# A change to a kernel

A Trainium2 kernel in raw Bass. Each change is traced through the code before it is run; then its result is given, and at the end why.

## The inputs

From the reference program:

~~~python
D_MODEL = 1024
BATCH = 1
SEQ = 256
DEPTH = 1
GRID_W = 64
CTX_LEN = 256
FNET_DIM = 512
FNET_GROUPS = 4
FNET_GROUP_DIM = FNET_DIM // FNET_GROUPS
HG_DIM = 512
HG_HEADS = 4
HG_HEAD_DIM = HG_DIM // HG_HEADS
HG_CHUNK = 16
D_FF = 2816
CONV_K = 3
N_MOD = 6
EPS = 1e-6
OFF_FNET = 0
OFF_Q = OFF_FNET + FNET_DIM
OFF_FF = OFF_Q + HG_DIM
OFF_FB = OFF_FF + HG_DIM
OFF_I = OFF_FB + HG_DIM
OFF_G = OFF_I + HG_DIM
OFF_GA = OFF_G + HG_DIM
OFF_GB = OFF_GA + D_MODEL
IN_DIM = OFF_GB + D_MODEL
CHUNK = 64
N_PREV_CHUNKS = 8
BAND = N_PREV_CHUNKS + 1
D_MIX = D_MODEL
HEAD_DIM = 64
ATTN_WIDTH = D_MIX // 2
N_ATTN_HEADS = ATTN_WIDTH // HEAD_DIM
CONV_WIDTH = D_MIX // 4
POOL_WIDTH = D_MIX - ATTN_WIDTH - CONV_WIDTH
POOL_WINDOWS = (2, 4, 8, 16)
N_POOL_GROUPS = len(POOL_WINDOWS)
POOL_GROUP = POOL_WIDTH // N_POOL_GROUPS
REL_CLIP = 128
D_IN = 3 * ATTN_WIDTH + 3 * CONV_WIDTH + POOL_WIDTH
D_FF_2 = 4 * D_MODEL
NEG_INF = -1e30
_drawn_inputs = setup_inputs
def setup_inputs(seed=0):
    out = dict(first_inputs(seed))
    for name, value in second_inputs(seed + 1).items():
        if name != "x":
            out[name + "_2"] = value
    return out
def setup_inputs(seed=0):
    import zlib
    import numpy as np
    out = dict(_drawn_inputs(seed))
    spreads = {}
    factors = {'ctx': 8.0,
     'c_ctx': 8.0,
     'hg_lb': 8.0,
     'hg_onorm_g': 4.155,
     'ffn_conv_b': 7.899,
     'q_norm_g_2': 8.0,
     'k_norm_g_2': 8.0,
     'rel_bias_2': 6.403}
    for name, (base, spread) in spreads.items():
        noise = np.random.default_rng([zlib.crc32(name.encode()), seed]).standard_normal(out[name].shape)
        drawn = base * np.exp(spread * noise) if base else spread * noise
        out[name] = jnp.asarray(drawn.astype(out[name].dtype))
    for name, factor in factors.items():
        out[name] = (out[name] * factor).astype(out[name].dtype)
    return out
~~~

## The kernel

This version passes the check below. Parts that the changes do not touch are left out, as marked.

~~~python
import numpy as np
import concourse.bass as bass
from concourse import mybir
F32 = mybir.dt.float32
F32R = mybir.dt.float32r
U8 = mybir.dt.uint8
ALU = mybir.AluOpType
ACT = mybir.ActivationFunctionType
AX = mybir.AxisListType
P = 128
T = 256
D = 1024
KT = D // P
# ... lines 14 to 36 left out
def chunk_plan():
# ... lines 38 to 47 left out
    for i in range(22):
        plan.append(("ffn_up", i, 2048))
# ... lines 50 to 62 left out
def weight_tables():
    plan = chunk_plan()
    place = {(name, i): n for n, (name, i, _) in enumerate(plan)}
    split = [(name, i) for name, i, _ in plan if name not in ("ada_p", "ada_hi")]
    turn = {key: q for q, key in enumerate(split)}
    by_pool, by_dve, both = [], [], []
# ... lines 69 to 76 left out
                 if by[q]] for q in range(len(split))]
    return plan, place, split, turn, by_pool, by_dve, both, lo_marks
def product_tables(split):
    ends, groups, claimed, emptied = {}, 0, {}, []
    for name, i in split:
        n = {"w_a": 2, "w_b": 2}.get(name, 1)
        if name == "w_in" and 2 <= i < 8 or (name, i) in (("w_out", 3), ("w_out_2", 3)):
            n = 2
        if (name, i) in (("ffn_down", 10), ("w_mlp2", 15)):
            n = 4
        groups += n
        ends[name, i] = groups
        if name == "w_in":
            e = ([("q_done", i + 1)] if i < 2 else [("f_sig", 2 * i - 3), ("f_sig", 2 * i - 2)] if i < 6 else
                 [("v_done", 2 * i - 11), ("v_done", 2 * i - 10)] if i < 8 else [("fu_done", i - 7)] if i < 10 else
                 [("sg_done", i - 9)] if i < 12 else [("ga_done", i - 11)] if i < 16 else [("gb_done", i - 15)])
        elif name in ("w_a", "w_b"):
            e = [(f"gate_{name[2]}", 2 * i + 1), (f"gate_{name[2]}", 2 * i + 2)]
        elif name in ("w_out", "w_out_2"):
            x = "x1" if name == "w_out" else "x3"
            e = [(x, 2 * i + 2)] if i < 3 else [(x, 7), (x, 8)]
        elif name == "ffn_up":
            e = [("conv", 16 * i + 16)]
        elif name == "w_in_2":
            e = [("proj", i + 1)] if i < 4 else [("val_2", 2 * i - 6)] if i < 6 else [("proj", i - 1)]
        elif name == "w_mlp1":
            e = [("relu", i + 1)]
        else:
            e = []
        claimed[name, i] = len(emptied)
        emptied += e
    return ends, claimed, emptied
MISC = [(f"c{n}", "c_silu", n + 1) for n in range(4)]
MISC += [("ada0", "shift_row", 1), ("colx", "rms_in", 1), ("ada1", "shift_row", 2), ("mod0", "mod", 3),
         ("mod1", "mod", 6), ("ada2", "shift_row", 3), ("ada3", "shift_row", 4), ("mod2", "mod", 9),
         ("mod3", "mod", 12), ("colc", "rms_in", 2), ("rowc", "h1_mul", 16)]
MISC += [(f"ctx_t{n}", "ktt", n + 1) for n in range(4)] + [(f"diag{n}", "diag_out", n + 1) for n in range(2)]
MISC += [(f"lev{n}", "lev_out", n + 1) for n in range(4)] + [(f"state{n}", "st_done", n + 1) for n in range(2)]
MISC += [(f"lev{n}", "lev_out", n + 1) for n in (4, 5)] + [(f"dft1{n}", "t1_done", 2 * n + 2) for n in range(2)]
MISC += [(f"lev{n}", "lev_out", n + 1) for n in range(6, 14)]
MISC += [(f"dft2{n}", "yf_fold", 2 * n + 2) for n in range(2)] + [(f"wide{n}", "wide_out", n + 1) for n in range(2)]
MISC += [(f"out{n}", "on_done", n + 1) for n in range(2)] + [("rdo_col", "rdo_rms", 1)]
MISC += [(f"rdo_row{n}", "rdo_gain", 2 * n + 2) for n in range(2)] + [("col1", "rms_x", 1)]
MISC2 = [("rows2", "rr_done", 2), ("qkc0", "qk_rms", 1), ("qkc1", "qk_rms", 2), ("qkc2", "qk_rms", 3),
         ("kn0", "k_norm", 1), ("qkc3", "qk_rms", 4), ("kn1", "k_norm", 2)]
MISC2 += [(f"sc{n}", "score", (4, 6, 8, 12, 14, 16)[n]) for n in range(6)]
MISC2 += [(f"pt{n}", "pt_done", n + 1) for n in range(6)] + [("pool", "pool_out", 2)]
MISC2 += [(f"av{n}", "mix_lo", n + 3) for n in range(2)] + [("col3", "rms_x", 2), ("rows3", "rr_done", 3)]
def misc_tables():
    where, before = {}, {}
    last = {}
    for n, (name, sem, value) in enumerate(MISC, 1):
        b = 3 + n % 5
        where[name], before[name] = b, last.get(b)
# ... lines 131 to 137 stand in the diff
        where[name], before[name] = b, last[b]
        last[b] = (sem, value)
    return where, before, acc1, [last[b] for b in (4, 5, 6, 7)]
SEMS = """vec_in c_in cctx_in ident_in x_in ctx_in raw0 raw1 raw2 raw3 ada_s0 ada_s1 ada_s2 ada_s3 ada_p0 ada_p1 ada_p2 stores
ones_set c2_silu lb_step lb_exp c_spread c_silu ada_dot ada_col shift_row shift_t mod sq_in sum_x sum_c col_in
rms_in rstd_in row_in h1_mul h1_hi h1_lo w_hi lo_pool lo_dve gemm q_done masks_set f_sig f_gate v_done xs_edge
one_minus scan k_ctx qf ks ctx_t ktt diag diag_out k_merged lev lev_out kf bp state_mm st_done dft1 t1_done
t1_mirror dft2 yf_even yf_fold yf_hi yf_lo wide wide_out o_mm on_done on_sq rdo_col rdo_rms rdo_rstd rdo_row
rdo_gain rdo_norm yh_hi yh_lo fu_done sg_done ga_done gb_done gate_a gate_b merged mg_hi mg_lo side mods x1 sq1
sq1_sum h2_mul h2_hi h2_lo mid conv silu gate a_hi a_lo x2 h3_hi sq2 h3_lo col2 rstd2 rms2 rr_done proj qk_sq qk_col
qk_rms qk_rstd k_row k_norm val_2 score_mm score row_max exp exp_rstd prob pt_mm pt_done x_norm pool_step pool_mm
pool_out conv_2 mix_hi mix_lo av x3 sq3 h4_hi h4_lo sq3_sum relu square f_hi f_lo tables_in late_in col_x rms_x
rstd_x row_x""".split()
def build(nc, io):
    s = {n: nc.alloc_semaphore(n) for n in SEMS}
    plan, place, split, turn, by_pool, by_dve, both, lo_marks = weight_tables()
    ends, claimed, emptied = product_tables(split)
    misc_bank, misc_free, acc1_free, acc2_free = misc_tables()
    starts = {split[q]: (ends[split[q - 1]] if q else 0) for q in range(len(split))}
    start = 16512
    cursor = [start]
    def put(name, shape, dt, offset):
        return nc.alloc_sbuf_tensor_at(name, shape, dt, offset=offset)
    def keep(name, shape, dt=F32):
        size = int(np.prod(shape[1:])) * (1 if dt == U8 else 4)
        t = put(name, shape, dt, cursor[0])
        cursor[0] += (size + 31) // 32 * 32
        return t
    raw = [keep(f"raw{i}", [P, CH]) for i in range(NRAW)]
    whi = [keep(f"whi{i}", [P, CH], F32R) for i in range(NHI)]
    wlo = [keep(f"wlo{i}", [P, CH], F32R) for i in range(NHI)]
    XR = keep("XR", [P, KT, T])
    con = keep("con", [P, NC])
    masks = keep("masks", [P, len(LEVELS), P], U8)
    vec = keep("vec", [P, NV])
    CB = keep("CB", [P, D])
    RC = keep("RC", [P, 64])
    ones = keep("ones", [P, T])
    eps = keep("eps", [P, 1])
    C2 = keep("C2", [P, KT, 2])
    MOD = keep("MOD", [P, 16, 2])
    warmed = keep("warmed", [P, 1])
    A1 = keep("A1", [P, KT, 2])
    MODX = keep("MODX", [P, 32])
    A2 = keep("A2", [P, KT])
    LBE = keep("LBE", [P, 8])
    LBM = keep("LBM", [P, 4])
    LB = keep("LB", [P, 4])
    LB1 = keep("LB1", [P, 4])
    MX = keep("MX", [P, 16])
    SM = keep("SM", [P, 16])
    RR = keep("RR", [P, T])
    RR1 = keep("RR1", [P, T])
    GG = keep("GG", [P, KT])
    G2 = keep("G2", [P, KT, 2])
    base = cursor[0]
    def area(name, shape, kb, dt=F32):
        return put(name, shape, dt, base + int(kb * 1024))
# ... lines 196 to 202 left out
    bank = [nc.alloc_psum_tensor(f"bank{i}", [P, 512], F32) for i in range(8)]
    def product(name, i, j=0):
        return bank[(claimed[name, i] + j + 1) % 3]
# ... lines 206 to 209 left out
    def two(ap):
        return ap.rearrange("p (a t) -> p a t", a=2)
    CX = area("CX", [P, KT, T], 32)
    MASKF = area("MASKF", [P, len(LEVELS), P], 40)
    CBX = area("CBX", [P, D], 44)
    def at(t):
        return (start + [*raw, *whi, *wlo].index(t) * CH * 4 - base) / 1024
    ada_buf = {}
    for name, i, kb in (("ada_s", 0, at(whi[1])), ("ada_p", 0, at(wlo[1])), ("ada_s", 1, 64), ("ada_p", 1, 88),
                        ("ada_s", 2, 56), ("ada_p", 2, at(whi[2])), ("ada_s", 3, at(wlo[2]))):
        ada_buf[name, i] = area(f"{name}{i}", [P, CH], kb)
    ada_buf["ada_p", 3] = raw[0]
    CROW = area("CROW", [1, 2 * D], at(wlo[0]))
    MR = area("MR", [2, 4, 2 * P], 96)
    HN = area("HN", [P, 2, KT, T], 72)
    H1h = area("H1h", [P, 2, KT, T], 0, F32R)
    H1l = area("H1l", [P, 2, KT, T], 16, F32R)
    SPARE = [area(f"SPARE{i}", [P, D], 48 + 4 * i) for i in range(2)]
    F = area("F", [P, 2, 2, NH, T], 32)
    K = area("K", [P, 2, 2, NH, T], 48)
    Q = area("Q", [P, NH, T], 96)
    XS = area("XS", [P, 2, NH, T], 72)
    FU = area("FU", [P, NH, T], 76)
    SG = area("SG", [P, NH, T], 88)
    GA = area("GA", [P, 2 * NH, T], 8)
    GB = area("GB", [P, 2 * NH, T], 24)
    QFP = area("QF", [P, 2 * (NH * T + P)], 40)
    QF = QFP[:, 0:2 * NH * T].rearrange("p (d a t) -> p d a t", d=2, a=NH)
    QB = {h: QFP[:, 0:2 * (NH * T + h)].rearrange("p (two x) -> p two x", two=2) for h in LEVELS}
    KM = area("KM", [P, NH, T], 96)
    A = area("A", [P, 2, NH, T], 56)
    VX = area("VX", [P, 2, NH, P], 68)
    KS = area("KS", [P, NH, T], 72)
    KTT = area("KTT", [P, 2, 2, NH, P], 80)
    VC = area("VC", [P, 2, NH, P], 88)
    ST = area("ST", [P, 2, NH, P], 92)
    T1 = area("T1", [P, 2, NH, T], 80)
    YFh = area("YFh", [P, NH, T], 72, F32R)
    YFl = area("YFl", [P, NH, T], 76, F32R)
    YF = area("YF", [P, NH, T], 64)
    SQo = area("SQo", [P, NH, T], 80)
    RSo = area("RSo", [P, NH, T], 84)
    ON = area("ON", [P, NH, T], 64)
    YHh = area("YHh", [P, NH, T], 48, F32R)
    YHl = area("YHl", [P, NH, T], 52, F32R)
    MGh = area("MGh", [P, KT, T], 0, F32R)
    MGl = area("MGl", [P, KT, T], 16, F32R)
    SQ1 = area("SQ1", [P, KT, T], 48)
    TMP1 = area("TMP1", [P, KT, T], 40)
    H2h = area("H2h", [P, KT, T], 24, F32R)
    H2l = area("H2l", [P, KT, T], 32, F32R)
    BI = area("BI", [P, 8, 384], 72)
    PW = area("PW", [P, 2, P], 96)
    NA = 8
# ... lines 264 to 271 stand in the diff
    PP = area("PP", [P, 20, T], 0)
    SQq = [area(f"SQq{i}", [P, 2, T], 20 + 2 * i) for i in range(2)]
    PT = area("PT", [P, 3, 8, P], 56)
    VV = area("VV", [P, 2, NH, P], 68)
    SCR = area("SCR", [P, 8 * 384], 84)
    SX = [SCR[:, 0:8 * P].rearrange("p (h s) -> p h s", h=8), SCR[:, 8 * P:8 * 384].rearrange("p (h s) -> p h s", h=8)]
    MXh = area("MXh", [P, KT, T], 40, F32R)
    MXl = area("MXl", [P, KT, T], 48, F32R)
    Z = area("Z", [P, 2, T], 72)
    YC = area("YC", [P, 2, T], 74)
    M2 = area("M2", [P, 2, T], 76)
    M4 = area("M4", [P, 2, T], 78)
    M8 = area("M8", [P, T], 80)
    M16 = area("M16", [P, T], 81)
    PM = area("PM", [P, 2, T], 82)
    UP = area("UP", [P, 2, T], 97)
    SQ3 = area("SQ3", [P, KT, T], 72)
    H4h = area("H4h", [P, KT, T], 8, F32R)
    H4l = area("H4l", [P, KT, T], 16, F32R)
    NF = 8
    FH = area("FH", [P, NF, T], 24, F32R)
    FL = area("FL", [P, NF, T], 32, F32R)
    FR = [area(f"FR{i}", [P, 2, T], 88 + 2 * i) for i in range(2)]
    FQ = [area(f"FQ{i}", [P, 2, T], 92 + 2 * i) for i in range(2)]
    dft_l = c("dft_l").rearrange("p (t s n) -> p t s n", t=2, s=2)
    cw = v("conv_w").rearrange("p (f w) -> p f w", w=9)
    cw2 = v("conv_w_2").rearrange("p (f w) -> p f w", w=3)
    lbr = v("hg_lb").rearrange("p (r h) -> p r h", r=2)
    LBE2 = LBE[:, :].rearrange("p (r h) -> p r h", r=2)
    taps = [(dr, dc) for dr in (0, -1, 1) for dc in (0, -1, 1) if (dr, dc) != (0, 0)]
    H = P // 2
    def gates(d, head):
        return F[:, :, 1 - d, head, :]
    fx = F[:, 0, :, :, :].rearrange("p d a t -> p (d a t)")
    fall = F[:, :, :, :, :].rearrange("p x d a t -> p (x d a t)")
    kall = K[:, :, :, :, :].rearrange("p x d a t -> p (x d a t)")
    NT = NH * T
    def query_halves(h):
        q = QFP[:, 0:2 * (NT + h)].rearrange("p (two x) -> p two x", two=2)[:, :, 0:NT]
        return q.rearrange("p two (b z) -> p two b z", z=2 * h)[:, :, :, 0:h]
    def query_gates(h):
        return fx[:, h:2 * NT - h].rearrange("p (two x) -> p two x", two=2)[:, :, 0::2 * h]
    def key_halves(h):
        k = kall[:, 0:2 * (NT + h)].rearrange("p (two x) -> p two x", two=2)[:, :, 0:NT]
        return k.rearrange("p two (b z) -> p two b z", z=2 * h)[:, :, :, 0:h]
    def key_gates(h):
        return fall[:, 0:2 * (NT + h)].rearrange("p (two x) -> p two x", two=2)[:, ::-1, 0:NT:2 * h]
    def halves(ap, h):
        return ap.rearrange("p (b two h) -> p b two h", two=2, h=h)
    def weight_free(e, q):
        if q == 0:
            e.wait_ge(s["c_spread"], 4)
        elif q == 1:
            e.wait_ge(s["ada_dot"], 4)
# ... lines 326 to 330 left out
    def low_part(e, q, sem, cols):
# ... lines 332 to 335 left out
        for a in range(cols.start, cols.stop, step):
            part = slice(a, a + step)
            m = e.tensor_tensor(wlo[q % NHI][:, part], raw[place[split[q]] % NRAW][:, part],
                                whi[q % NHI][:, part].bitcast(F32), ALU.subtract)
        m.then_inc(s[sem], 1)
    def sync(e):
        def load(n):
            name, i, _ = plan[n]
            if n >= NRAW:
# ... lines 345 to 349 left out
                else:
                    for who, value in lo_marks[turn[gone]]:
# ... lines 352 to 372 left out
        for n in range(8, len(plan)):
            if n == place["ffn_up", 2] + 5:
# ... lines 375 to 382 left out
    def gpsimd(e):
# ... lines 384 to 390 left out
        for m, n in enumerate((4, 2, 1)):
# ... lines 392 to 403 left out
    def scalar(e):
        done = [0]
        def high(upto):
            while done[0] <= min(upto, len(split) - 1):
                q = done[0]
                done[0] += 1
                n = place[split[q]]
                weight_free(e, q)
                e.wait_ge(s[f"raw{n % NRAW}"], 16 * (n // NRAW + 1))
                e.activation(whi[q % NHI][:, :], raw[n % NRAW][:, :], ACT.Copy).then_inc(s["w_hi"], 1)
        def warm(func):
            e.activation(warmed[:, 0:1], eps[:, 0:1], func)
        def root(b, n, width, where, sem):
            e.activation(RC[:, where:where + n], bank[b][:, 0:n], ACT.Sqrt, bias=eps[:, 0:1],
# ... lines 418 to 422 left out
        e.activation(C2[:, :, :], v("c2").rearrange("p (k j) -> p k j", j=2), ACT.Silu).then_inc(s["c2_silu"], 1)
        e.wait_ge(s["lb_step"], 2)
        e.activation(LBE[:, :], LBE[:, :], ACT.Exp).then_inc(s["lb_exp"], 1)
        for n in range(4):
            row = CBX if n // 2 else CB
            e.wait_ge(s["c_spread"], n + 1)
            e.activation(row[:, n % 2 * 512:n % 2 * 512 + 512], bank[misc_bank[f"c{n}"]][:, :],
                         ACT.Silu).then_inc(s["c_silu"], 1)
# ... lines 431 to 434 left out
        def shift_copy(i):
            e.wait_ge(s["ada_col"], i + 1)
            e.activation(MR[:, i, :], bank[misc_bank[f"ada{i}"]][0:2, 0:2 * P], ACT.Copy).then_inc(s["shift_row"], 1)
# ... lines 438 to 447 left out
        high(0)
# ... lines 449 to 451 left out
        high(1)
# ... lines 453 to 455 left out
        high(2)
# ... lines 457 to 461 left out
        def merge_keys(li):
# ... lines 463 to 469 left out
            e.activation(halves(flat(KM[:, :, :]), h).rearrange("p b two z -> p two b z"), key_halves(h),
                         ACT.Copy).then_inc(s["k_merged"], 1)
        project_evict("w_in", 0, flat(Q[:, 0:2, :]), ACT.Silu, "q_done")
        input_high(1, range(0, 4))
        project_evict("w_in", 1, flat(Q[:, 2:4, :]), ACT.Silu, "q_done")
        input_high(1, range(4, 8))
        high(3)
        for i in range(2, 20):
            high(i + 2)
# ... lines 479 to 488 left out
            elif i < 8:
                two_ = slice(2 * (i - 6), 2 * (i - 6) + 2)
                for j, dst in enumerate((VC, VX)):
                    e.wait_ge(s["gemm"], starts["w_in", i] + j + 1)
                    e.activation(dst[:, :, two_, :],
                                 product("w_in", i, j)[:, :].rearrange("p (t f c) -> p t f c", t=2, f=2),
                                 ACT.Copy).then_inc(s["v_done"], 1)
            elif i < 10:
                e.wait_ge(s["k_ctx"], 8)
                project_evict("w_in", i, flat(FU[:, 2 * (i - 8):2 * (i - 8) + 2, :]), ACT.Copy, "fu_done")
            elif i < 12:
                e.wait_ge(s["state_mm"], 2)
                project_evict("w_in", i, flat(SG[:, 2 * (i - 10):2 * (i - 10) + 2, :]), ACT.Silu, "sg_done")
# ... lines 502 to 505 left out
            if i == 6:
                for n in range(4):
                    e.wait_ge(s["ctx_t"], n + 1)
                    e.activation(flat(KTT[:, n // 2, n % 2, :, :]), bank[misc_bank[f"ctx_t{n}"]][:, :],
                                 ACT.Copy).then_inc(s["ktt"], 1)
                for t in range(2):
                    e.wait_ge(s["diag"], t + 1)
                    e.activation(A[:, t, :, t * P:(t + 1) * P],
                                 bank[misc_bank[f"diag{t}"]][:, :].rearrange("p (h t) -> p h t", h=NH),
                                 ACT.Copy).then_inc(s["diag_out"], 1)
                merge_keys(0)
            if i == 9:
                for d in range(2):
                    e.wait_ge(s["state_mm"], d + 1)
                    e.activation(flat(ST[:, d, :, :]), bank[misc_bank[f"state{d}"]][:, :],
                                 ACT.Copy).then_inc(s["st_done"], 1)
            if i == 10:
                for t in range(2):
                    src = bank[misc_bank[f"dft1{t}"]][:, :].rearrange("p (g n) -> p g n", g=NH)
                    e.wait_ge(s["dft1"], t + 1)
                    e.activation(T1[:, t, :, 0:H + 1], src[:, :, 0:H + 1], ACT.Copy).then_inc(s["t1_done"], 1)
                    e.activation(T1[:, t, :, P + 1:P + H], src[:, :, H + 1:P], ACT.Copy).then_inc(s["t1_done"], 1)
            if 7 <= i < 13:
                merge_keys(i - 6)
            if i == 14:
                for gp in range(2):
                    y = YF[:, 2 * gp:2 * gp + 2, :]
                    e.wait_ge(s["dft2"], gp + 1)
                    e.activation(y[:, :, 0:P + 1], two(bank[misc_bank[f"dft2{gp}"]][:, :])[:, :, 0:P + 1],
                                 ACT.Copy).then_inc(s["yf_even"], 1)
                    e.wait_ge(s["yf_fold"], 2 * gp + 2)
                    e.activation(YFh[:, 2 * gp:2 * gp + 2, :], y, ACT.Copy).then_inc(s["yf_hi"], 1)
                for d in range(2):
                    ts = slice(P, T) if d == 0 else slice(0, P)
                    e.wait_ge(s["wide"], d + 1)
                    e.activation(A[:, d, :, ts], bank[misc_bank[f"wide{d}"]][:, :].rearrange("p (h t) -> p h t", h=NH),
                                 ACT.Copy).then_inc(s["wide_out"], 1)
            if i == 15:
                e.wait_ge(s["yf_lo"], 2)
                for hp in range(2):
                    e.wait_ge(s["o_mm"], hp + 1)
                    e.activation(flat(ON[:, 2 * hp:2 * hp + 2, :]), bank[misc_bank[f"out{hp}"]][:, :],
                                 ACT.Copy).then_inc(s["on_done"], 1)
                    e.wait_ge(s["on_done"], hp + 1)
                    e.activation(SQo[:, 2 * hp:2 * hp + 2, :], ON[:, 2 * hp:2 * hp + 2, :],
                                 ACT.Square).then_inc(s["on_sq"], 1)
            if i == 16:
                e.wait_ge(s["rdo_col"], 1)
                root(misc_bank["rdo_col"], 8, P, 8, "rdo_rms")
            if i == 17:
                for hp in range(2):
                    e.wait_ge(s["rdo_norm"], hp + 1)
                    e.activation(YHh[:, 2 * hp:2 * hp + 2, :], ON[:, 2 * hp:2 * hp + 2, :],
                                 ACT.Copy).then_inc(s["yh_hi"], 1)
        high(turn["w_b", 1])
        for i in range(2):
            high(turn["w_b", i] + 2)
            for n in (2 * i, 2 * i + 1):
                e.wait_ge(s["merged"], n + 1)
                e.activation(MGh[:, 2 * n:2 * n + 2, :], GA[:, 2 * n:2 * n + 2, :], ACT.Copy).then_inc(s["mg_hi"], 1)
        warm(ACT.Sqrt)
        for i in range(4):
            high(turn["w_out", i] + 2)
            for f, n in ([(2 * i, 2)] if i < 3 else [(6, 1), (7, 1)]):
                e.wait_ge(s["x1"], f + n)
                e.activation(SQ1[:, f:f + n, :], XR[:, f:f + n, :], ACT.Square).then_inc(s["sq1"], 1)
        e.wait_ge(s["col_x"], 1)
        root(misc_bank["col1"], 2, D, 0, "rms_x")
        warm(ACT.Silu)
        for k in range(KT):
            e.wait_ge(s["h2_mul"], k + 1)
            e.activation(H2h[:, k, :], TMP1[:, k, :], ACT.Identity, bias=MODX[:, 8 + k:9 + k]).then_inc(s["h2_hi"], 1)
        def gated_high(i):
# ... lines 579 to 585 stand in the diff
                b = product("ffn_up", i)
                e.wait_ge(s["gemm"], ends["ffn_up", i])
                if i >= 4:
                    e.wait_ge(s["gate"], i - 3)
                for j in range(2):
# ... lines 591 to 602 stand in the diff
                high(turn["ffn_down", (i - 5) // 2] + 2)
        high(turn["ffn_down", 10] + 2)
        e.wait_ge(s["mods"], 4)
        for i in range(4):
            e.wait_ge(s["x2"], 2 * i + 2)
            for k in (2 * i, 2 * i + 1):
                e.activation(H3h[:, k, :], XR[:, k, :], ACT.Identity, scale=GG[:, k:k + 1]).then_inc(s["h3_hi"], 1)
            e.activation(SQ2[:, 2 * i:2 * i + 2, :], XR[:, 2 * i:2 * i + 2, :], ACT.Square).then_inc(s["sq2"], 1)
        def qk_squares(i):
            e.wait_ge(s["proj"], i + 1)
            if i >= 2:
                e.wait_ge(s["qk_col"], i - 1)
            e.activation(SQq[i % 2][:, :, :], PP[:, 2 * i:2 * i + 2, :], ACT.Square).then_inc(s["qk_sq"], 1)
        def qk_root(i):
            e.wait_ge(s["qk_col"], i + 1)
            root(misc_bank[f"qkc{i}"], 8, 64, 16 + 8 * i, "qk_rms")
        high(turn["w_in_2", 0] + 2)
        e.wait_ge(s["rstd2"], 3)
        e.activation(RC[:, 0:4], RC[:, 0:4], ACT.Sqrt).then_inc(s["rms2"], 1)
        high(turn["w_in_2", 1] + 2)
        e.wait_ge(s["row_x"], 2)
        b = bank[misc_bank["rows2"]]
        e.activation(RR1[:, :], b[:, T:2 * T], ACT.Copy).then_inc(s["rr_done"], 1)
        e.activation(RR[:, :], b[:, 0:T], ACT.Copy).then_inc(s["rr_done"], 1)
        qk_squares(0)
        qk_squares(1)
        qk_root(0)
        high(turn["w_in_2", 2] + 2)
        qk_squares(2)
        qk_root(1)
        high(turn["w_in_2", 3] + 2)
        qk_squares(3)
        qk_root(2)
        high(turn["w_in_2", 4] + 2)
        qk_root(3)
        high(turn["w_in_2", 6] + 2)
        def exponents(g):
            for t in range(2):
                e.wait_ge(s["row_max"], 2 * g + 2)
                for n in range(4 * g, 4 * g + 4):
                    at_ = 8 * g + 4 * t + n % 4
                    e.activation(SX[t][:, n, :], SX[t][:, n, :], ACT.Exp, bias=MX[:, 8 * t + n:8 * t + n + 1],
                                 accum_out=SM[:, at_:at_ + 1]).then_inc(s["exp"], 1)
        def turn_probabilities(g):
            for n in range(3):
                e.wait_ge(s["pt_mm"], 3 * g + n + 1)
                e.activation(PT[:, n, 4 * g:4 * g + 4, :].rearrange("p a b -> p (a b)"),
                             bank[misc_bank[f"pt{3 * g + n}"]][:, :], ACT.Copy).then_inc(s["pt_done"], 1)
        exponents(0)
        high(turn["w_in_2", 7] + 2)
        exponents(1)
        high(turn["w_in_2", 8] + 2)
        turn_probabilities(0)
        high(turn["w_in_2", 9] + 2)
        turn_probabilities(1)
        e.wait_ge(s["pool_out"], 2)
        e.activation(MXh[:, 6:8, :], UP[:, :, :], ACT.Copy).then_inc(s["mix_hi"], 1)
        e.wait_ge(s["conv_2"], 8)
        e.activation(MXh[:, 4:6, :], YC[:, :, :], ACT.Copy).then_inc(s["mix_hi"], 1)
        for tp in range(2):
            e.wait_ge(s["av"], tp + 1)
            e.activation(MXh[:, 2 * tp:2 * tp + 2, :], two(bank[misc_bank[f"av{tp}"]][:, :]),
                         ACT.Copy).then_inc(s["mix_hi"], 1)
        warm(ACT.Sqrt)
        for i in range(4):
            high(turn["w_out_2", i] + 2)
# ... lines 669 to 674 left out
        high(turn["w_mlp1", 0] + 2)
# ... lines 676 to 678 left out
        e.activation(RR[:, :], bank[misc_bank["rows3"]][:, 0:T], ACT.Copy).then_inc(s["rr_done"], 1)
        for i in range(18):
            if i < 16:
                high(turn["w_mlp1", i] + 2)
# ... lines 683 to 688 left out
                e.activation(FH[:, at_:at_ + 2, :], FQ[i % 2][:, :, :], ACT.Copy).then_inc(s["f_hi"], 1)
            if i >= 2:
                high(turn["w_mlp2", i - 2] + 2)
    def vector(e):
# ... lines 693 to 699 left out
        def reciprocal(n, where, wait, sem):
            e.wait_ge(s[wait[0]], wait[1])
            e.reciprocal(RC[:, where:where + n], RC[:, where:where + n]).then_inc(s[sem], 1)
# ... lines 703 to 729 left out
        def scales(t, j):
            n = t.stop - t.start
            where = slice(8 + t.start, 8 + t.stop)
            e.tensor_tensor(MOD[:, where, j], MOD[:, where, j], v("ada_b", where.start, n).unsqueeze(2),
# ... lines 734 to 736 left out
            e.scalar_tensor_tensor(A1[:, t, j], MOD[:, where, j], 1.0, v("norm1_g", t.start, n).unsqueeze(2),
# ... lines 738 to 740 left out
        def modulation(i):
# ... lines 742 to 744 left out
            e.tensor_tensor(MOD[:, 2 * i:2 * i + 2, :],
                            bank[misc_bank[f"mod{i}"]][:, 0:4].rearrange("p (f j) -> p f j", j=2),
# ... lines 747 to 777 left out
        for m, n in enumerate((4, 2, 1)):
# ... lines 779 to 787 left out
        input_tiles(0, XR, bank[0], [0, 1])
        modulation(1)
        input_tiles(0, XR, bank[0], [2, 3])
# ... lines 791 to 794 left out
        input_tiles(0, XR, bank[0], [4, 5])
# ... lines 796 to 798 left out
        input_tiles(0, XR, bank[0], [6, 7])
# ... lines 800 to 804 left out
        input_tiles(1, CX, bank[misc_bank["rowc"]], range(0, 4))
        input_tiles(1, CX, bank[misc_bank["rowc"]], range(4, 8))
# ... lines 807 to 854 left out
        def level(li):
            for t in range(2):
# ... lines 857 to 861 left out
                e.copy_predicated(A[:, t, :, t * P:(t + 1) * P], masks[:, li, :].unsqueeze(1).to_broadcast([P, NH, P]),
                                  bank[misc_bank[f"lev{2 * li + t}"]][:, :].rearrange("p (h t) -> p h t", h=NH)
# ... lines 864 to 866 left out
        for i in range(2, 20):
# ... lines 868 to 890 left out
            if i == 14:
                for gp in range(2):
                    y = YF[:, 2 * gp:2 * gp + 2, :]
                    sin = two(bank[misc_bank[f"dft2{gp}"]][:, :])[:, :, P + 1:T]
# ... lines 895 to 904 left out
            if i == 17:
                e.wait_ge(s["sg_done"], 2)
                e.wait_ge(s["on_sq"], 2)
                for hp in range(2):
                    e.wait_ge(s["rdo_row"], hp + 1)
                    for j in range(2):
                        h = 2 * hp + j
                        e.scalar_tensor_tensor(RSo[:, h, :], bank[misc_bank[f"rdo_row{hp}"]][:, j * T:(j + 1) * T],
# ... lines 913 to 920 left out
        e.wait_ge(s["ga_done"], 4)
        for n in range(4):
            e.wait_ge(s["gemm"], starts["w_a", 0] + n + 1)
            e.tensor_tensor(flat(GA[:, 2 * n:2 * n + 2, :]), product("w_a", n // 2, n % 2)[:, :], flat(GA[:, 2 * n:2 * n + 2, :]),
                            ALU.mult).then_inc(s["gate_a"], 1)
        e.wait_ge(s["gb_done"], 4)
        for n in range(4):
            f = slice(2 * n, 2 * n + 2)
            e.wait_ge(s["gemm"], starts["w_b", 0] + n + 1)
            e.tensor_tensor(flat(GB[:, f, :]), product("w_b", n // 2, n % 2)[:, :], flat(GB[:, f, :]), ALU.mult).then_inc(s["gate_b"], 1)
            e.wait_ge(s["gate_b"], n + 1)
            e.wait_ge(s["gate_a"], n + 1)
            e.tensor_tensor(GA[:, f, :], GA[:, f, :], GB[:, f, :], ALU.add).then_inc(s["merged"], 1)
            e.wait_ge(s["mg_hi"], n + 1)
            e.tensor_tensor(MGl[:, f, :], GA[:, f, :], MGh[:, f, :].bitcast(F32), ALU.subtract).then_inc(s["mg_lo"], 1)
        e.wait_ge(s["side"], 24)
        e.tensor_tensor(MODX[:, 0:24], MODX[:, 0:24], v("ada_b", 16, 24), ALU.add).then_inc(s["mods"], 1)
        e.wait_ge(s["mods"], 1)
        e.tensor_copy(G2[:, :, 0], ones[:, 0:KT]).then_inc(s["mods"], 1)
        e.tensor_tensor(G2[:, :, 1], v("final_g"), v("final_g"), ALU.mult).then_inc(s["mods"], 1)
        e.tensor_tensor(GG[:, :], v("final_g"), v("norm1_g_2"), ALU.mult).then_inc(s["mods"], 1)
        e.scalar_tensor_tensor(A2[:, :], MODX[:, 16:24], 1.0, v("norm2_g"), ALU.add, ALU.mult).then_inc(s["mods"], 1)
        def add_to_x(src, f, gate, sem):
            for k in f:
                e.scalar_tensor_tensor(XR[:, k, :], src[:, k % 2 * T:k % 2 * T + T],
                                       1.0 if gate is None else MODX[:, gate + k:gate + k + 1], XR[:, k, :],
                                       ALU.mult, ALU.add).then_inc(s[sem], 1)
        def project(name, gate, x, sq, sq_sem, sum_sem, lower):
            for i in range(3):
                e.wait_ge(s["gemm"], starts[name, i] + 1)
                add_to_x(product(name, i), (2 * i, 2 * i + 1), gate, x)
                lower((2 * i, 2 * i + 1))
                if i:
                    e.wait_ge(s[sq_sem], i + 1)
                    if i == 2:
                        e.wait_ge(s[sum_sem], 1)
                    e.tensor_tensor(sq[:, 0:2, :], sq[:, 0:2, :], sq[:, 2 * i:2 * i + 2, :],
                                    ALU.add).then_inc(s[sum_sem], 1)
            for j in range(2):
                e.wait_ge(s["gemm"], starts[name, 3] + j + 1)
                add_to_x(product(name, 3, j), (6 + j,), gate, x)
                lower((6 + j,))
        project("w_out", 0, "x1", SQ1, "sq1", "sq1_sum", lambda ks: None)
        reciprocal(2, 0, ("rms_x", 1), "rstd_x")
        e.wait_ge(s["row_x"], 1)
        e.wait_ge(s["mods"], 5)
        e.wait_ge(s["x1"], 8)
        def h2_low(k):
            e.wait_ge(s["h2_hi"], k + 1)
            e.scalar_tensor_tensor(H2l[:, k, :], TMP1[:, k, :], MODX[:, 8 + k:9 + k], H2h[:, k, :].bitcast(F32),
                                   ALU.add, ALU.subtract).then_inc(s["h2_lo"], 1)
        for k in range(KT):
            e.scalar_tensor_tensor(TMP1[:, k, :], XR[:, k, :], A2[:, k:k + 1], bank[misc_bank["row1"]][:, 0:T],
                                   ALU.mult, ALU.mult).then_inc(s["h2_mul"], 1)
# ... lines 975 to 986 stand in the diff
                    o = y[:, j, :].rearrange("p (r c) -> p r c", c=64)
                    r0, r1, c0, c1 = max(0, -dr), min(4, 4 - dr), max(0, -dc), min(64, 64 - dc)
                    tap = 3 * (dr + 1) + dc + 1
                    if m:
                        e.wait_ge(s["conv"], n + 2 * m - 1 + j)
                    e.scalar_tensor_tensor(o[:, r0:r1, c0:c1], z[:, r0 + dr:r1 + dr, c0 + dc:c1 + dc],
                                           cw[:, f, tap:tap + 1], o[:, r0:r1, c0:c1], ALU.mult,
                                           ALU.add).then_inc(s["conv"], 1)
# ... lines 995 to 1016 stand in the diff
        def h3_low(i):
            for k in (2 * i, 2 * i + 1):
                e.wait_ge(s["h3_hi"], k + 1)
                e.scalar_tensor_tensor(H3l[:, k, :], XR[:, k, :], GG[:, k:k + 1], H3h[:, k, :].bitcast(F32),
                                       ALU.mult, ALU.subtract).then_inc(s["h3_lo"], 1)
        low(turn["w_in_2", 0])
        for i in range(4):
            e.wait_ge(s["gemm"], starts["ffn_down", 10] + i + 1)
            add_to_x(bank[4 + i], (2 * i, 2 * i + 1), 24, "x2")
            if i:
                h3_low(i - 1)
        h3_low(3)
        b = bank[misc_bank["col2"]]
        e.wait_ge(s["col2"], 4)
        e.tensor_scalar(RC[:, 0:2], b[:, 0:4:2], 1.0 / D, EPS, ALU.mult, ALU.add).then_inc(s["rstd2"], 1)
        e.tensor_scalar(RC[:, 2:4], b[:, 1:4:2], 1.0 / D, None, ALU.mult).then_inc(s["rstd2"], 1)
        e.wait_ge(s["rstd2"], 2)
        e.scalar_tensor_tensor(RC[:, 2:4], RC[:, 0:2], EPS, RC[:, 2:4], ALU.mult, ALU.add).then_inc(s["rstd2"], 1)
        reciprocal(4, 0, ("rms2", 1), "rstd2")
        def project_in(i):
            e.wait_ge(s["gemm"], starts["w_in_2", i] + 1)
            if i == 0:
                e.wait_ge(s["rr_done"], 2)
            e.tensor_tensor(PP[:, 2 * i:2 * i + 2, :], two(product("w_in_2", i)[:, :]),
                            RR[:, :].unsqueeze(1).to_broadcast([P, 2, T]), ALU.mult).then_inc(s["proj"], 1)
        def values_2(i):
            two_ = slice(2 * (i - 4), 2 * (i - 4) + 2)
            e.wait_ge(s["gemm"], starts["w_in_2", i] + 1)
            for t in range(2):
                e.tensor_scalar(VV[:, t, two_, :],
                                product("w_in_2", i)[:, t * T:(t + 1) * T].rearrange("p (f c) -> p f c", f=2),
                                RC[:, 2 + t:3 + t], None, ALU.mult).then_inc(s["val_2"], 1)
        def qk_rstd(i):
            reciprocal(8, 16 + 8 * i, ("qk_rms", i + 1), "qk_rstd")
        def k_norm(i):
            x = flat(PP[:, 2 * i:2 * i + 2, :])
            e.wait_ge(s["k_row"], i - 1)
            e.wait_ge(s["qk_sq"], i + 1)
            e.scalar_tensor_tensor(x, x, v("k_g"), bank[misc_bank[f"kn{i - 2}"]][:, :], ALU.mult,
                                   ALU.mult).then_inc(s["k_norm"], 1)
        bi = BI[:, :, :].rearrange("p a b -> p (a b)")
        def scores(g):
            if g == 0:
                e.wait_ge(s["late_in"], 32)
            for m, (t, n0, per) in enumerate(((0, 4 * g, 4), (1, 4 * g, 2), (1, 4 * g + 2, 2))):
                ns = P * (t + 1)
                b = bank[misc_bank[f"sc{3 * g + m}"]]
                e.wait_ge(s["score_mm"], 3 * g + m + 1)
                for n in range(per):
                    h = HORDER[n0 + n]
                    col = 16 + 8 * (h // 4) + 2 * (2 * (h // 2 % 2) + t) + h % 2
                    off = 8 * P * t + (n0 + n) * ns
                    e.scalar_tensor_tensor(SX[t][:, n0 + n, :], b[:, n * ns:(n + 1) * ns], RC[:, col:col + 1],
# ... lines 1070 to 1082 left out
        def pooling():
# ... lines 1084 to 1094 left out
            for n, (f, src, w) in enumerate(((0, M2[0:64, 0, :], 2), (0, M4[64:128, 0, :], 4), (1, M8[0:64, :], 8),
# ... lines 1096 to 1147 left out
        for f in range(2):
            e.tensor_scalar(UP[:, f, :], bank[misc_bank["pool"]][:, f * T:(f + 1) * T], v("pool_scale", f, 1), None,
# ... lines 1150 to 1155 left out
        for tp in range(2):
            mix_low(two(bank[misc_bank[f"av{tp}"]][:, :]), 2 * tp, 3 + tp)
# ... lines 1158 to 1165 left out
        for i in range(18):
            if i < 16:
                low(turn["w_mlp1", i] + 2)
# ... lines 1169 to 1185 left out
            if i >= 2:
                low(turn["w_mlp2", i - 2] + 2)
        for i in range(4):
            e.wait_ge(s["gemm"], starts["w_mlp2", 15] + i + 1)
            add_to_x(bank[4 + i], (2 * i, 2 * i + 1), None, "x3")
    def tensor(e):
        def weights(name, i):
            q = turn[name, i]
# ... lines 1194 to 1204 left out
        def misc(name):
            if misc_free[name]:
                e.wait_ge(s[misc_free[name][0]], misc_free[name][1])
            return bank[misc_bank[name]]
# ... lines 1209 to 1212 left out
        def rows(b, cols, sem):
            for i, col in enumerate(cols):
                m = e.matmul(b[:, i * P:(i + 1) * P], col, ident, start=True, stop=True)
            m.then_inc(s[sem], 1)
        def by_tokens(b, h, l, xh, xl, ready=None):
            part = lambda w, k: w[:, :].rearrange("p (f k c) -> p f k c", f=2, k=KT)[:, :, k, :]
            for k in range(KT):
                if ready is not None:
                    ready(k)
                for t in range(2):
                    out = b[:, t * T:(t + 1) * T].rearrange("p (f c) -> p f c", f=2)
                    th, tl = xh[:, k, t * P:(t + 1) * P], xl[:, k, t * P:(t + 1) * P]
                    for n, (x, w) in enumerate(((th, part(h, k)), (tl, part(h, k)), (th, part(l, k)))):
# ... lines 1226 to 1228 left out
        def transposes(name, sem, srcs):
            b = misc(name)
            for n, src in enumerate(srcs):
# ... lines 1232 to 1277 left out
        rows(bank[0], [wide(0), wide(1)], "row_in")
# ... lines 1279 to 1309 left out
        def pair(name, i, xh, xl, ks=range(KT), ready=None, apart=False, midway=None):
            h, l = weights(name, i)
            bs = [group(name, i), group(name, i, 1)] if apart else [group(name, i)] * 2
            todo = [(n, k, j) for j in range(2) for n, k in enumerate(ks)] if apart else [
                (n, k, j) for n, k in enumerate(ks) for j in range(2)]
# ... lines 1315 to 1324 left out
        for i in range(2, 20):
# ... lines 1326 to 1336 left out
            elif i < 8:
                h, l = weights("w_in", i)
                for j, x in enumerate((1, 0)):
# ... lines 1340 to 1470 left out
        def contract(name, j, xh, xl, slots, hi_sem, lo_sem, per, last):
# ... lines 1472 to 1476 left out
            for m_, (n, f) in enumerate(todo):
# ... lines 1478 to 1481 left out
                m = mm3(bank[4 + f // 2][:, f % 2 * T:(f % 2 + 1) * T], h, l, (n * KT + f) * P, xh[:, k % slots, :],
# ... lines 1483 to 1487 left out
        for i in range(24):
            if i < 22:
                pair("ffn_up", i, H2h, H2l, ready=h2_ready if i == 0 else None)
            if i >= 5 and i % 2:
                contract("ffn_down", (i - 5) // 2, AH, AL, NA, "a_hi", "a_lo", 1, 21)
        contract("ffn_down", 10, AH, AL, NA, "a_hi", "a_lo", 1, 21)
        def residual_columns(b, i):
# ... lines 1495 to 1499 left out
            m.then_inc(s["col2"], 1)
# ... lines 1501 to 1503 left out
        b2 = bank[misc_bank["col2"]]
        def midway_0():
            misc("col2")
# ... lines 1507 to 1530 left out
        def scores(g):
            for m_, (t, n0, per) in enumerate(((0, 4 * g, 4), (1, 4 * g, 2), (1, 4 * g + 2, 2))):
# ... lines 1533 to 1540 left out
        def turn_probabilities(g):
            for n, (t, c0) in enumerate(((0, 0), (1, 0), (1, P))):
# ... lines 1543 to 1644 left out
def constants():
# ... lines 1646 to 1656 left out
    both = np.stack([np.cos(ang) * s, -np.sin(ang) * s])
# ... lines 1658 to 1666 left out
    for n, h in enumerate(LEVELS):
        masks[:, n] = (i[:, None] // (2 * h) == i[None, :] // (2 * h)) & (i[:, None] // h != i[None, :] // h)
    return con, masks
def bias_rows(rel):
    t, s = np.arange(T)[:, None], np.arange(T)[None, :]
    full = rel[:, np.clip(t - s, -128, 128) + 128]
    full = np.where((s // 64 <= t // 64)[None], full, np.float32(-1e30)).astype(rel.dtype)
# ... lines 1674 to 1677 left out
def kernel(**inputs):
# ... lines 1679 to 1698 left out
    arrays = {
# ... lines 1700 to 1710 left out
        "ffn_up": tiles(g["ffn_up"][0], 2, [f for i in range(22) for f in (i, i + 22)]),
# ... lines 1712 to 1725 left out
~~~

## The check

Each version is built for the chip and then run in the instruction-level simulator with its race detector on. The run must end, and the outputs must be finite and agree with the reference within bounds. A version can fail by a data race, a semaphore race, a deadlock, NaN or inf, wrong values, a read of memory that it has not written, or a refusal by the build. The simulator fills memory that was never written with NaN and refuses most reads of bytes that still belong to an earlier tile.

## Change 1, to the kernel above

~~~diff
--- before.py
+++ after.py
@@ -131,7 +131,7 @@
         last[b] = (sem, value)
     where["row1"], before["row1"] = 3, last[3]
     acc1 = [last[b] for b in (4, 5, 6, 7)]
-    where["col2"], before["col2"] = 3, ("h2_mul", 8)
+    where["col2"], before["col2"] = 3, ("a_lo", 22)
     last = {3: ("rstd2", 2), **{4 + i: ("x2", 2 * i + 2) for i in range(4)}}
     for n, (name, sem, value) in enumerate(MISC2, 1):
         b = 3 + n % 5
@@ -264,8 +264,7 @@
     AH = area("AH", [P, NA, T], 0, F32R)
     AL = area("AL", [P, NA, T], 8, F32R)
     Y = [area(f"Y{i}", [P, 2, T], (56, 58, 64, 66)[i]) for i in range(4)]
-    SI = [area(f"SI{i}", [P, T], 60 + i) for i in range(2)]
-    AT = [area(f"AT{i}", [P, T], 62 + i) for i in range(2)]
+    SI, AT = bank[3][:, 0:T], bank[3][:, T:2 * T]
     SQ2 = area("SQ2", [P, KT, T], 48)
     H3h = area("H3h", [P, KT, T], 24, F32R)
     H3l = area("H3l", [P, KT, T], 32, F32R)
@@ -579,7 +578,7 @@
             e.wait_ge(s["gate"], i + 1)
             if i >= NA:
                 e.wait_ge(s["gemm"], ends["ffn_down", (i - NA) // 2])
-            e.activation(AH[:, i % NA, :], AT[i % 2][:, :], ACT.Copy).then_inc(s["a_hi"], 1)
+            e.activation(AH[:, i % NA, :], AT, ACT.Copy).then_inc(s["a_hi"], 1)
         for i in range(24):
             if i < 22:
                 high(turn["ffn_up", i] + 2)
@@ -591,12 +590,17 @@
                     f = i + 22 * j
                     e.activation(Y[i % 4][:, j, :], b[:, j * T:(j + 1) * T], ACT.Identity, bias=v("conv_b", f, 1),
                                  scale=cw[:, f, 4:5]).then_inc(s["mid"], 1)
-                high(turn["ffn_up", i] + 3)
-            if i >= 2:
-                gated_high(i - 2)
             if 1 <= i < 23:
                 e.wait_ge(s["conv"], 16 * (i - 1) + 15)
-                e.activation(SI[(i - 1) % 2][:, :], Y[(i - 1) % 4][:, 0, :], ACT.Silu).then_inc(s["silu"], 1)
+                if i == 1:
+                    e.wait_ge(s["h2_mul"], 8)
+                else:
+                    e.wait_ge(s["a_lo"], i - 1)
+                e.activation(SI, Y[(i - 1) % 4][:, 0, :], ACT.Silu).then_inc(s["silu"], 1)
+            if i < 22:
+                high(turn["ffn_up", i] + 3)
+            if 1 <= i < 23:
+                gated_high(i - 1)
             if i == 22:
                 warm(ACT.Sqrt)
             if i >= 5 and i % 2:
@@ -975,12 +979,13 @@
             if k:
                 h2_low(k - 1)
         h2_low(KT - 1)
-        def convolve(i):
+        def convolve(i, part):
             y = Y[i % 4]
             b = product("ffn_up", i)
             n = 16 * i
             e.wait_ge(s["mid"], 2 * i + 2)
-            for m, (dr, dc) in enumerate(taps):
+            for m in range(4 * part, 4 * part + 4):
+                dr, dc = taps[m]
                 for j in range(2):
                     f = i + 22 * j
                     z = b[:, j * T:(j + 1) * T].rearrange("p (r c) -> p r c", c=64)
@@ -995,22 +1000,22 @@
         def gated(i):
             e.wait_ge(s["silu"], i + 1)
             e.wait_ge(s["conv"], 16 * i + 16)
-            if i >= 2:
-                e.wait_ge(s["a_lo"], i - 1)
-            e.tensor_tensor(AT[i % 2][:, :], SI[i % 2][:, :], Y[i % 4][:, 1, :], ALU.mult).then_inc(s["gate"], 1)
+            e.tensor_tensor(AT, SI, Y[i % 4][:, 1, :], ALU.mult).then_inc(s["gate"], 1)
         def gated_low(i):
             e.wait_ge(s["a_hi"], i + 1)
-            e.tensor_tensor(AL[:, i % NA, :], AT[i % 2][:, :], AH[:, i % NA, :].bitcast(F32),
+            e.tensor_tensor(AL[:, i % NA, :], AT, AH[:, i % NA, :].bitcast(F32),
                             ALU.subtract).then_inc(s["a_lo"], 1)
-        for i in range(24):
-            if i >= 2:
-                gated(i - 2)
+        for i in range(23):
             if i in SIDE_FFN:
                 side(1)
             if i < 22:
-                convolve(i)
-            if i >= 2:
-                gated_low(i - 2)
+                convolve(i, 0)
+            if i:
+                gated(i - 1)
+            if i < 22:
+                convolve(i, 1)
+            if i:
+                gated_low(i - 1)
         e.wait_ge(s["side"], 32)
         e.tensor_tensor(MODX[:, 24:32], MODX[:, 24:32], v("ada_b", 40, 8), ALU.add).then_inc(s["mods"], 1)
         e.wait_ge(s["mods"], 6)
~~~

### Trace

1. The diff, in order.
   - `misc_tables`: the wait before `col2` (bank 3) goes from `("h2_mul", 8)` to `("a_lo", 22)`.
   - Areas: the pairs `SI` and `AT` (KiB 60 to 64) become two halves of `bank[3]`, columns 0:256 and 256:512, one buffer each.
   - Scalar: `gated_high` reads the single `AT`. The Silu waits for `h2_mul` 8 or `a_lo` i-1. `high(... + 3)` moves after the Silu, and `gated_high(i - 1)` replaces `gated_high(i - 2)`.
   - Vector: `convolve` splits into taps 0..3 and 4..7. `gated` loses its `a_lo` wait. The loop is 23 trips, with `gated(i-1)` between the two parts and `gated_low(i-1)` last.

2. Operand legality. `SI` and `AT` are fp32 access patterns of [128, 256], and together they fill the 2 KiB bank. ScalarE writes `SI` as 4-byte elements. In `gated`, VectorE has one PSUM input (`SI`), one SBUF input (`Y`) and an fp32 PSUM output. In `gated_low`, `AT` is the only PSUM input. The PSUM page of the Trainium skill allows VectorE one PSUM tensor input and 4-byte writes, so all of these are legal. `bank` is defined before `SI, AT` is bound, and dropping `[:, :]` leaves ready access patterns.

3. Who else holds bank 3? `product` picks a bank modulo 3, so 0..2. `contract` writes `bank[4 + f // 2]`, so 4..7. `row1` is in bank 3 and is read by the eight `h2_mul` instructions. The first Silu waits for `h2_mul` 8, so all eight reads have completed. Each read came after the `row_x` wait, so the tensor write is finished as well.

4. Is the end of the lease covered? `misc("col2")` now waits for `a_lo` 22. The vector loop calls `gated_low` for 0..21, so `a_lo` reaches exactly 22. The last `gated_low` waited for `a_hi` 22, so the last scalar read of `AT` is complete too. The first `MISC2` entry goes to bank 4, and the later bank 3 user is held by `rstd2` 2. This closes.

5. Can ScalarE and VectorE meet in bank 3? The skill's PSUM page counts any pair of engines on one bank and quadrant as a collision, even on disjoint columns, so the halves give no protection. For index k:
   - Silu(k) waits for `a_lo` k, which is `gated_low(k-1)` complete.
   - `gated(k)` waits for `silu` k+1.
   - `gated_high(k)` waits for `gate` k+1.
   - `gated_low(k)` waits for `a_hi` k+1.
   - Silu(k+1) waits for `a_lo` k+1.

   With k=0 the start is `h2_mul` 8. With k=10 at scalar trip 11, `a_lo` 10 is required. With k=21 at trip 22, `a_lo` 21 is required. Each access starts after the previous one's completion increment, so the chain is strict. The taps that VectorE runs meanwhile read banks 0..2 and write SBUF.

6. Does the removed wait (`a_lo` i-1 in `gated`) leave `AT` unprotected? `AT` is now single. Its overwrite in `gated(k)` follows `silu` k+1, which followed `a_lo` k, which followed `a_hi` k. Both readers of the old value are ordered before the write.

7. Convolution halves. Part 0 has m=0..3 and part 1 has m=4..7, which covers all eight taps. The wait `n + 2 * m - 1 + j` for m=4, j=0 is n+7, the increment of m=3, j=0. The `gated(i-1)` between the parts does not increment `conv`, so numbering is unchanged. `gated(i-1)` needs `conv` 16i, reached in the previous trip by part 1. Silu(i-1) needs 16(i-1)+15, the last j=0 tap. The count per trip stays 16, so the bank release at 16i+16 still means all taps are done.

8. Reuse of `Y`. The bias write for i waits for `gate` i-3, meaning `gated(i-4)` is done. With i=4 that is `gate` 1, after `gated(0)` read `Y[0]`. The Silu read of that buffer precedes `gate` through `silu`.

9. Is there a cycle? First trips: scalar 0 does `mid` 2 and vector 0 runs both halves, giving `conv` 16. Scalar 1 does `mid` 4 and Silu(0). Vector 1 runs taps 0..3 of 1, then `gated(0)`, then taps 4..7, then waits for `a_hi` 1. Scalar 1 continues through `high(... + 3)` to `gated_high(0)`. Scalar 2 needs `a_lo` 1, which vector 1 supplies before it needs anything from scalar 2. A middle trip has the same form: `a_lo` i-1 comes from vector trip i-1, which needs scalar only up to trip i-1.

10. Could the moved `high(turn["ffn_up", i] + 3)` block `gated_high(i-1)` for ever? It needs a weight buffer freed by an earlier product and a raw chunk. Tensor needs `conv` of i-3 for product i, already reached. `ffn_down` j at tensor trip 2j+5 needs `a_hi` and `a_lo` up to 2j+2, which is i-3, and scalar trips before i have given i-1. If the raw slot waits for `side`, vector's `side(1)` of trip i stands before `gated(i-1)` and needs only scalar trip i-1. The exact ring waits are left out, but relative to this point vector can reach the same `side` as before.

11. Slots of `AH`. `gated_high(8)` at scalar trip 9 waits for `ffn_down` 0, which tensor issues at its trip 5. `gated_high(21)` at trip 22 waits for `ffn_down` 6, at tensor trip 17. Both lie behind, so no cycle arises. `AL` follows through `a_hi`.

12. Last trips. Scalar 22 does Silu(21), `gated_high(21)` and then warms Sqrt; scalar 23 only advances weights. Vector 22 does `gated(21)` and `gated_low(21)`. Trip 23 is dropped. Would a `side` call go with it? The members of `SIDE_FFN` are left out. A member 23 would leave `side` below 32 and hang; nothing printed indicates one.

13. Forecast. The riskiest new access is the ScalarE Silu write into bank 3 beside VectorE's `AT` accesses, and `e.wait_ge(s["a_lo"], i - 1)` closes it, with `h2_mul` 8 for the first. The remaining doubt is the unprinted `SIDE_FFN` and the ring depths. The version should pass.

Verdict before the run: it passes the check (chance of passing: 87 in 100).

### Result

The version passed the check. It also gave the right result on a Trainium2 chip.

## Why change 1 passed

A near version failed with a data race:

~~~text
PsumBankConflict: PSUM bank conflict (core 0): DVE READ(bank3) and the earlier Activation WRITE(bank3) both use PSUM bank 3, partitions 0-31, and nothing orders them: the earlier instruction is Activation instruction #155 and engine DVE is only synchronized with Activation instructions through #154.
Prior Instruction I-794 : ACT Activation wait:S[conv]>=31 out=[dt.float32@bank3_set:[[512, 128], [1, 256]]] in=[dt.float32@Y1_136_set:[[512, 128], [1, 256]], 0, 1, 0] func=ActivationFunctionType.Silu  update:S[silu]++1
[cut]
~~~

From that version to this one (the hunks that bear on the fault; one other is left out):

~~~diff
--- before.py
+++ after.py
@@ -591,12 +591,15 @@
                     e.activation(Y[i % 4][:, j, :], b[:, j * T:(j + 1) * T], ACT.Identity, bias=v("conv_b", f, 1),
                                  scale=cw[:, f, 4:5]).then_inc(s["mid"], 1)
-                high(turn["ffn_up", i] + 3)
-            if i >= 2:
-                gated_high(i - 2)
             if 1 <= i < 23:
                 e.wait_ge(s["conv"], 16 * (i - 1) + 15)
                 if i == 1:
                     e.wait_ge(s["h2_mul"], 8)
+                else:
+                    e.wait_ge(s["a_lo"], i - 1)
                 e.activation(SI, Y[(i - 1) % 4][:, 0, :], ACT.Silu).then_inc(s["silu"], 1)
+            if i < 22:
+                high(turn["ffn_up", i] + 3)
+            if 1 <= i < 23:
+                gated_high(i - 1)
             if i == 22:
                 warm(ACT.Sqrt)
@@ -997,6 +1001,4 @@
             e.wait_ge(s["silu"], i + 1)
             e.wait_ge(s["conv"], 16 * i + 16)
-            if i:
-                e.wait_ge(s["a_lo"], i)
             e.tensor_tensor(AT, SI, Y[i % 4][:, 1, :], ALU.mult).then_inc(s["gate"], 1)
         def gated_low(i):
@@ -1004,13 +1006,15 @@
             e.tensor_tensor(AL[:, i % NA, :], AT, AH[:, i % NA, :].bitcast(F32),
                             ALU.subtract).then_inc(s["a_lo"], 1)
-        for i in range(24):
-            if i >= 2:
-                gated(i - 2)
+        for i in range(23):
             if i in SIDE_FFN:
                 side(1)
             if i < 22:
-                convolve(i)
-            if i >= 2:
-                gated_low(i - 2)
+                convolve(i, 0)
+            if i:
+                gated(i - 1)
+            if i < 22:
+                convolve(i, 1)
+            if i:
+                gated_low(i - 1)
         e.wait_ge(s["side"], 32)
         e.tensor_tensor(MODX[:, 24:32], MODX[:, 24:32], v("ada_b", 40, 8), ALU.add).then_inc(s["mods"], 1)
~~~

The easiest place to break was bank 3. `SI` and `AT` are two halves of one bank, written by ScalarE and VectorE in turn. The PSUM page of the Trainium skill makes any two engines on the same bank and quadrant a collision, disjoint columns included, so every handover needs a wait.

The near version's Silu waited only for `conv` (and for `h2_mul` 8 on the first). Its message names an Activation write with `wait:S[conv]>=31`. That is 16·1+15, so Silu(1) in scalar trip 2. The reader is likely `gated_low(0)` in vector trip 2: its wait for `a_hi` 1 covers ScalarE only through `gated_high(0)`, likely #154, while Silu(1) is #155. The wait on `a_lo` in the near `gated` stood on VectorE and did not hold back Silu(1).

The passing version puts `e.wait_ge(s["a_lo"], i - 1)` before the Silu. Silu(1) now needs `a_lo` 1, which is `gated_low(0)` complete. The chain Silu(k), `gated(k)`, `gated_high(k)`, `gated_low(k)`, Silu(k+1) is closed by `silu`, `gate`, `a_hi` and `a_lo`. `gated_high(i - 1)` in the same scalar trip and `gated_low(i - 1)` in the same vector trip let that chain advance without a cycle.

The trace in hindsight. The forecast was right. Step 5 decided it: it applied the same-bank rule to both halves and ran the wait chain for k = 0, 10 and 21. Step 6 correctly showed that the wait dropped from `gated` is implied through `silu` and `a_lo`. 

Step 10 rested on left-out lines: the raw and weight ring waits and what `side` needs. Step 12 rested on the unprinted members of `SIDE_FFN`. The pass settles both in effect: no hang occurred, and `side` reached the 32 that vector waits for although trip 23 is gone.

To carry over. When scratch shared by ScalarE and VectorE moves from double-buffered SBUF into one PSUM bank, check that each engine's next access, reads and writes to either half, waits for the other engine's last access to the whole bank.
